# A change to a kernel

A Trainium2 kernel in raw Bass. Each change is traced through the code before it is run; then its result is given, and at the end why.

## The inputs

From the reference program:

~~~python
D_MODEL = 1024
BATCH = 1
SEQ = 512
DEPTH = 2
RMS_EPS = 1e-6
LN_EPS = 1e-5
N_EVEN = (DEPTH + 1) // 2
N_ODD = DEPTH // 2
GLA_WIDTH = D_MODEL // 2
GLA_HEADS = 4
GLA_DK = GLA_WIDTH // 2 // GLA_HEADS
GLA_DV = GLA_WIDTH // GLA_HEADS
GLA_KEY = GLA_HEADS * GLA_DK
GLA_GATE_RANK = 16
GLA_TAU = 16.0
GLA_CHUNK = 64
SGU_WIDTH = D_MODEL - GLA_WIDTH
SGU_GROUPS = 4
SGU_GROUP_DIM = SGU_WIDTH // SGU_GROUPS
SGU_CHUNK = 128
EVEN_SPLITS = (GLA_KEY, GLA_KEY, GLA_WIDTH, GLA_WIDTH, GLA_GATE_RANK, SGU_WIDTH, SGU_WIDTH)
EVEN_IN = sum(EVEN_SPLITS)
RWKV_WIDTH = D_MODEL // 2
RWKV_HEAD = 64
RWKV_HEADS = RWKV_WIDTH // RWKV_HEAD
RWKV_DECAY_RANK = 32
RWKV_AAA_RANK = 32
RWKV_GATE_RANK = 96
RWKV_GN_EPS = 64e-5
RWKV_SPLITS = (RWKV_WIDTH, RWKV_WIDTH, RWKV_WIDTH, RWKV_DECAY_RANK, RWKV_AAA_RANK, RWKV_GATE_RANK)
RWKV_IN = sum(RWKV_SPLITS)
CONV_WIDTH = D_MODEL - RWKV_WIDTH
CONV_KERNEL = 31
ODD_IN = RWKV_IN + 2 * CONV_WIDTH
D_FF = 4 * D_MODEL
~~~

The reference program's inputs, by name, type and shape:

~~~text
x: float32 [1, 512, 1024]
norm_mix: float32 [2, 1024]
norm_ffn: float32 [2, 1024]
w_up: float32 [2, 1024, 4096]
w_down: float32 [2, 4096, 1024]
norm_final: float32 [1024]
even_w_in: float32 [1, 1024, 2576]
even_w_out: float32 [1, 1024, 1024]
gla_w_alpha2: float32 [1, 16, 256]
gla_b_alpha: float32 [1, 256]
gla_norm: float32 [1, 512]
sgu_ln_g: float32 [1, 512]
sgu_ln_b: float32 [1, 512]
sgu_w: float32 [1, 4, 128, 128]
sgu_b: float32 [1, 4, 128]
odd_w_in: float32 [1, 1024, 2720]
odd_w_out: float32 [1, 1024, 1024]
rwkv_mu: float32 [1, 1696]
rwkv_w0: float32 [1, 512]
rwkv_w2: float32 [1, 32, 512]
rwkv_a0: float32 [1, 512]
rwkv_a2: float32 [1, 32, 512]
rwkv_g2: float32 [1, 96, 512]
rwkv_k_k: float32 [1, 512]
rwkv_k_a: float32 [1, 512]
rwkv_r_k: float32 [1, 8, 64]
rwkv_gn_g: float32 [1, 512]
rwkv_gn_b: float32 [1, 512]
conv_w: float32 [1, 31, 512]
conv_b: float32 [1, 512]
conv_ln_g: float32 [1, 512]
conv_ln_b: float32 [1, 512]
~~~

## The kernel

This version passes the check below. Parts that the changes do not touch are left out, as marked.

~~~python
import concourse.bass as bass
from concourse import mybir
from contextlib import ExitStack
import numpy as np
D = 1024
SEQ = 512
FF = 4 * D
P = 128
KD = D // P
TT = SEQ // P
GLA_CHUNK = 64
RW_CHUNK = 128
# ... lines 13 to 15 left out
EXP_HALF = float(np.exp(-0.5))
LEVELS = 7
COLUMN_HALVES = [slice(0, 64), slice(64, 128)]
# ... lines 19 to 34 left out
                  ("mu_r", 4), ("w0", 4), ("a0", 4), ("k_k", 4), ("k_a", 4), ("r_k", 4), ("gn_g", 4),
                  ("gn_b", 4), ("conv_b", 4), ("ln_g", 4), ("ln_b", 4), ("conv_w", 4 * TAPS)):
    COLS[_name] = (sum(n for _, n in COLS.values()), _n)
# ... lines 38 to 44 stand in the diff
NMASK = sum(n for _, n in MCOLS.values())
def build(nc, xT_in, weights, cols_in, mats_in, masks_in, sgu_ln_in, sgu_w_in, alpha_w_in, low_w_in, out):
    f32, f32r, u8 = mybir.dt.float32, mybir.dt.float32r, mybir.dt.uint8
    ALU, ACT, AX = mybir.AluOpType, mybir.ActivationFunctionType, mybir.AxisListType
    MUL, ADD, SUB = ALU.mult, ALU.add, ALU.subtract
    ctx = ExitStack()
    with ctx:
        def tensors(stack):
            def sb(name, shape, dt=f32):
                return stack.enter_context(nc.sbuf_tensor(name, shape, dt))
            return sb
        sb = tensors(ctx)
# ... lines 57 to 64 left out
        mats = sb("mats", [P, 3, P])
# ... lines 66 to 73 left out
        IDENT, ONES, BLK = mats[:, 0, :], mats[:, 1, :], mats[:, 2, :]
# ... lines 75 to 78 left out
        def mask(name, a=0, b=512):
            at = MCOLS[name][0]
            return masks[:, at + a:at + b]
# ... lines 82 to 118 left out
            S = sb("S", [P, 8, 2, P])
# ... lines 120 to 138 left out
        with ExitStack() as own:
# ... lines 140 to 144 left out
            bT = sb("bT", [P, SEQ])
# ... lines 146 to 150 left out
            AR = sb("AR", [P, 2, TT, 2, P])
            vtok = sb("vtok", [P, TT, P])
# ... lines 153 to 161 stand in the diff
            t_b = sb("t_b", [P, SEQ])
            t_c = sb("t_c", [P, SEQ])
# ... lines 164 to 181 left out
        ps = ctx.enter_context(nc.psum_tensor("ps", [P, 8, 512], f32))
        def bank(b, a=0, c=512):
            return ps[:, b, a:c]
# ... lines 185 to 190 left out
        def of_head(t, n, h2):
            return t[:, n, h2:h2 + 1].broadcast_to([P, 64])
        def of_tokens(t, n):
            return t[:, n:n + 1].broadcast_to([P, P])
        def as2(ap, B):
            return ap.rearrange("p (q b) -> p q b", b=B)
        sems = {}
        def s(name):
            if name not in sems:
# ... lines 200 to 211 stand in the diff
            if g < len(FIRST_BANKS):
                return FIRST_BANKS[g]
# ... lines 214 to 229 left out
        LN = ["st", "mv", "rs", "scaled", "gain"]
# ... lines 231 to 261 left out
        def taps_in(c, counts):
            ends = [sum(counts[:i + 1]) for i in range(len(counts))]
            return [[("taps", c, e - n, e)] if n else [] for n, e in zip(counts, ends)]
        ORDER1 = [("slice", t, q) for q in range(4) for t in (0, 2)] + [("stat",)] + quarters([4]) + [("spread",)] \
# ... lines 266 to 269 left out
            + [("dyn", 0, 1)] + quarters([15])[:3] + [("bonus", 0), ("slice", 15, 3)]
# ... lines 271 to 274 left out
        LEVEL_TAPS = {0: [5, 5, 2, 4, 1, 2, 3], 1: [5, 5, 2, 2, 1, 1, 3], 2: [5, 5, 2, 2, 1, 1, 3],
                      3: [1, 3, 5, 2, 5, 4, 5]}
        for c in range(CT):
# ... lines 278 to 283 left out
            taps = taps_in(c, LEVEL_TAPS[c] + ([left, 0, 0, 0] if c == 3 else
                                               [0, left // 2, left - left // 2, 0]))
            mid, end, late = [[] for _ in range(LEVELS)], [[] for _ in range(LEVELS)], []
            if c:
                for i, lv in enumerate((1, 2, 3, 4, 6)):
                    mid[lv] += [("post", c - 1, i)]
                    end[lv] += [("post_v", c - 1, i)]
            if c + 1 < CT:
                mid[1] += [("zw", c + 1)]
                mid[2] += [("za", c + 1)]
                end[2] += [("decay_v", c + 1, 0)]
                mid[3] += [("decay", c + 1, 1), ("ksq", c + 1)]
                end[3] += [("decay_v", c + 1, 1)]
                mid[4] += [("ks", c + 1), ("decay", c + 1, 2)]
                end[4] += [("ks_v", c + 1), ("decay_v", c + 1, 2), ("kn", c + 1), ("kn_v", c + 1)]
                end[5] += [("dyn", c + 1, 0)]
                late += [("dyn", c + 1, 1)]
            for i in range(6):
                ORDER1 += [("scores", c, i)] + fill(SCORE_N[c][i])
# ... lines 303 to 309 stand in the diff
                    ORDER1 += [("conv_sq",)]
                ORDER1 += [("st", c, n)] + (late if n == 0 else [])
                if c + 1 < CT and n == (3 if c == 2 else 2):
                    ORDER1 += [("bonus", c + 1)]
                ORDER1 += taps[LEVELS + n]
                if c == CT - 1 and n < 3:
                    ORDER1 += [("m", n)]
                if c == CT - 1 and n >= 1:
                    ORDER1 += [("conv_ln", n - 1)]
            ORDER1 += [("ysb", c)]
        ORDER1 += [("conv_ln", 3), ("post", CT - 1, 0), ("post_v", CT - 1, 0), ("conv_ln", 4), ("post", CT - 1, 1),
                   ("out", 0, 0, 3), ("post", CT - 1, 2), ("post_v", CT - 1, 2), ("out", 1, 0, 3), ("post", CT - 1, 3),
                   ("conv_ln", 5), ("post_v", CT - 1, 3), ("post", CT - 1, 4), ("post_v", CT - 1, 4),
                   ("m", 3), ("m", 4), ("m", 5), ("m", 6), ("m", 7)]
        ORDER1 += [("out", 0, 3, 7), ("out", 1, 3, 7), ("out", 0, 7, 8), ("out", 1, 7, 8)]
# ... lines 325 to 330 left out
        for at, step in enumerate(ORDER1):
# ... lines 332 to 335 left out
            coming = [other[0] for other in ORDER1[at + 1:at + 4]]
            if not scaled_yet or "dx" in coming:
# ... lines 338 to 341 left out
            for t in held:
                order += [("evac_a", t), ("evac_q", t)]
                if t == held[-1] and t < 14 and coming[:1] in (["slice"], ["taps"]):
# ... lines 345 to 348 left out
        ORDER1 = order
        order, pieces = [], []
        for step in ORDER1:
# ... lines 352 to 355 left out
        ORDER1 = order + pieces
# ... lines 357 to 361 left out
        def _(sp):
# ... lines 363 to 368 left out
            sp.dma_start(mats[:, :, :], mats_in).then_inc(s("mats_loaded"), 16)
# ... lines 370 to 405 left out
        def _(act):
            def cut_hi(n, i=None, j=0):
# ... lines 408 to 411 left out
                act.activation(w_hi[:, n % 2, :], w_raw[:, n % 2, :], ACT.Copy).then_inc(s("hi_done"), 1)
# ... lines 413 to 422 left out
            def spread(m):
                act.wait_ge(s("spread_done"), m + 1)
                act.activation(rn[:, :], bank(6), ACT.Copy).then_inc(s("rn_done"), 1)
            def h_cut(m, k):
# ... lines 427 to 430 left out
                act.activation(h_hi[:, k, :], x[:, k, :], ACT.Copy, scale=col(NORMS[m], k)).then_inc(s("h_hi_done"), 1)
# ... lines 432 to 471 left out
            def cut_hi_loop(n, i, per):
                act.wait_ge(s(f"raw_loaded{n % 2}"), i * 16 + 16 * (n // 2 + 1))
                act.wait_ge(s("gemm_done"), i * per + FIRST_TILE[n - 1])
                act.activation(w_hi[:, n % 2, :], w_raw[:, n % 2, :], ACT.Copy).then_inc(s("hi_done"), 1)
# ... lines 476 to 484 left out
            act.activation(w_hi[:, 0, 0:1024], w_raw[:, 0, 0:1024], ACT.Copy).then_inc(s("hi_done"), 1)
# ... lines 486 to 511 left out
            def tok(kind, half, t):
# ... lines 513 to 520 left out
                fn = {"v": ACT.Copy, "sv": ACT.Gelu_apprx_tanh, "u": ACT.Gelu_apprx_tanh, "g": ACT.Silu}[kind]
# ... lines 522 to 528 left out
            def ktok_(c):
                act.wait_ge(s("ktr_done"), c + 1)
                act.activation(k_tok[:, 2 * c:2 * c + 2, :], bank(4 + c).rearrange("p (t n) -> p t n", n=256),
                               ACT.Copy).then_inc(s("ktok_done"), 1)
# ... lines 533 to 535 left out
            def gla_o(t):
# ... lines 537 to 539 left out
                act.activation(o_sb.rearrange("p (a n) -> p a n", a=2), ps[:, 4:6, 0:256],
                               ACT.Copy).then_inc(s("osb_done"), 1)
                act.wait_ge(s("oms_done"), t + 1)
                act.activation(o_sd[:, t, :], o_ms[:, t, :], ACT.Sqrt, bias=EPS_RMS, scale=1.0 / P).then_inc(s("osd_done"), 1)
            def m_hi(kk, b, count, scale=1.0):
                act.wait_ge(s("mtr_done"), count)
                act.activation(M_HI0[kk], bank(b), ACT.Copy, scale=scale).then_inc(s("m_hi_done"), 1)
# ... lines 547 to 564 left out
            def evac_q(t):
                if t < 14:
                    i = [u for u in ROWS if u < 14].index(t)
                    act.wait_ge(s("psh_done"), i + 1)
                    act.wait_ge(s("zeroed"), 5)
                    act.wait_ge(*evacuated(g1(t) - 1))
                    act.activation(dsh[:, :], psh[:, i % 2, 1:SEQ + 1], ACT.Copy, scale=om_mu[:, i:i + 1])\
# ... lines 572 to 582 left out
            def cut(n, part):
# ... lines 584 to 587 left out
                i = act.activation(w_hi[:, n % 2, at], w_raw[:, n % 2, at], ACT.Copy)
# ... lines 589 to 612 left out
            def ks(c):
                act.wait_ge(s("ksum_done"), c + 1)
                act.activation(k_norm[:, :, :], bank(6, 0, 2 * TT).rearrange("p (n h) -> p n h", h=2),
# ... lines 616 to 625 stand in the diff
                        act.activation(dst[:, :, :], bank((2, 7, 2)[b]).rearrange("p (t n) -> p t n", n=P), ACT.Copy)\
                           .then_inc(s(name), 1)
            def tx(c, lv, b):
# ... lines 629 to 636 stand in the diff
            def u_(c, n):
                act.wait_ge(s("u_mm"), 4 * c + n + 1)
                act.activation(U[:, :], bank(2, 128, 256), ACT.Copy).then_inc(s("u_done"), 1)
            def ysb(c):
                act.wait_ge(s("y_mm"), 4 * c + 4)
                if c:
                    act.wait_ge(*post_step("ym", c - 1))
                act.activation(y[:, :], bank(7), ACT.Copy).then_inc(s("y_sb"), 1)
            def post(c, i):
# ... lines 646 to 660 left out
            def conv_ln(i):
# ... lines 662 to 670 left out
            def m(i):
# ... lines 672 to 675 left out
                else:
                    act.wait_ge(s("cs_done"), k - CT + 1)
# ... lines 678 to 684 stand in the diff
                    steps[name](*a)
            out_cuts(3, N_OUT1)
# ... lines 687 to 689 left out
        def _(pe):
# ... lines 691 to 708 left out
            def token_sums(src, start, stop):
                for t in range(TT):
                    mm = pe.matmul(ps[:, 2 + t, 0:1], src[:, t * P:t * P + P], ONES[:, 0:1], start=start, stop=stop)
                return mm
            def stat(m):
# ... lines 714 to 724 left out
                for t in range(TT):
                    mm = pe.matmul(ps[:, 7, t:t + 1], src[:, t * P:t * P + P], ONES[:, 0:1], start=True, stop=True)
                mm.then_inc(s("stat_done"), 1)
            def spread(m):
                pe.wait_ge(s("rrms_done"), m + 1)
                for t in range(TT):
                    mm = pe.matmul(bank(6, t * P, t * P + P), of_tokens(rrms, t), IDENT, start=True, stop=True)
# ... lines 732 to 851 left out
            def gla_o(t):
# ... lines 853 to 861 left out
                for h0 in range(0, 4, 2):
                    at = slice(P * (h0 // 2), P * (h0 // 2) + P)
                    for h in (h0, h0 + 1):
                        for e, to in enumerate(COLUMN_HALVES):
                            ah = 256 * (h % 2) + at.start + 64 * e
                            mm = pe.matmul(ps[to, 4 + h % 2, at], att[:, t % 2, ah:ah + 64], v_tok[:, t, P * h:P * h + P],
                                           start=True, stop=(2 * t + e == 0))
                    for h, hr in zip((h0, h0 + 1), COLUMN_HALVES):
                        for e, to in enumerate(COLUMN_HALVES):
                            n = 2 * t + e
                            if n:
                                mm = pe.matmul(ps[to, 4 + h % 2, at], q_dec[hr, h // 2, 64 * n:64 * n + 64],
# ... lines 874 to 885 left out
            def m_tr(src, i, b):
                for t in range(TT):
                    mm = pe.transpose(bank(b, P * t, P * t + P), src[:, t, P * i:P * i + P], IDENT)
# ... lines 889 to 945 left out
            def kn(c):
                pe.wait_ge(s("knorm_done"), c + 1)
                pe.wait_ge(s("kn_step"), 2 * c + 2)
                for n in range(TT):
                    for h2, r in enumerate(COLUMN_HALVES):
                        mm = pe.matmul(ps[r, 6, n * P:n * P + P], of_head(k_norm, n, h2), IDENT, start=True, stop=True)
                mm.then_inc(s("kn_mm"), 1)
            def bonus(c):
# ... lines 954 to 956 left out
            def scores(c, i):
                pe.wait_ge(*dyn_step("rt", c))
                for yy in range(2 * i, 2 * i + 2) if i < 4 else ():
                    n, h2 = yy // 2, yy % 2
                    r = slice(64 * h2, 64 * h2 + 64)
                    if yy >= 2:
                        pe.wait_ge(s("score_done"), 8 * c + yy - 1)
# ... lines 964 to 970 stand in the diff
                      .then_inc(s("score_mm"), 1)
# ... lines 972 to 979 stand in the diff
                    return
                if c:
                    pe.wait_ge(s("y_sb"), c)
                for b, src in enumerate((vT, bT, kT)):
                    if b == 2:
                        pe.wait_ge(s("vtok_done"), c + 1)
                    for n in range(TT):
                        mm = pe.transpose(bank((2, 7, 2)[b], P * n, P * n + P), src[:, n * P:n * P + P], IDENT)
                    mm.then_inc(s("tok_tr"), 1)
# ... lines 989 to 1020 stand in the diff
                    pe.wait_ge(s("u_done"), 4 * c + n)
                if n:
                    for h2, r in enumerate(COLUMN_HALVES):
                        for to in COLUMN_HALVES:
                            pe.matmul(ps[to, 2 + h2, 0:64], AR[r, c % 2, n, 0, to], Sp[r, :], start=True, stop=False)
                for h2 in range(2):
                    yy = 2 * n + h2
                    for to in COLUMN_HALVES:
                        mm = pe.matmul(ps[to, 2 + h2, 0:64], SC[:, yy, 256 + to.start:256 + to.stop],
                                       vtok[:, n, 64 * h2:64 * h2 + 64], start=(n == 0), stop=True)
                mm.then_inc(s("g_mm"), 1)
            def u_(c, n):
                pe.wait_ge(s("g_done"), 4 * c + n + 1)
                for h2 in range(2):
                    for to in COLUMN_HALVES:
                        mm = pe.matmul(ps[to, 2, 128 + 64 * h2:192 + 64 * h2], XT[:, 2 * n + h2, to],
                                       G[:, 64 * h2:64 * h2 + 64], start=True, stop=True)
                mm.then_inc(s("u_mm"), 1)
            def st(c, n):
# ... lines 1040 to 1042 left out
                if n < TT - 1:
                    for r in COLUMN_HALVES:
                        pe.matmul(ps[r, 2, 256:320], btok[:, n, r], U[:, r], start=True, stop=False)
                    for r in COLUMN_HALVES:
                        mm = pe.matmul(ps[r, 2, 256:320], ktok[:, n, r], vtok[:, n, r], start=False, stop=True)
                    mm.then_inc(s("s_mm"), 1)
                at = slice(n * P, n * P + P)
                if n:
                    for r in COLUMN_HALVES:
                        pe.matmul(ps[r, 7, at], Sp[r, :], AR[r, c % 2, n, 1, :], start=True, stop=False)
                for h2, r in enumerate(COLUMN_HALVES):
                    pe.matmul(ps[r, 7, at], U[:, r], SC[:, 2 * n + h2, 128:256], start=(n == 0), stop=False)
                for h2, r in enumerate(COLUMN_HALVES):
                    mm = pe.matmul(ps[r, 7, at], vtok[:, n, r], SC[:, 2 * n + h2, 384:512], start=False, stop=True)
                mm.then_inc(s("y_mm"), 1)
            def post(c, i):
# ... lines 1059 to 1068 left out
                if i == 3:
                    pe.wait_ge(*post_step("yrs", c))
                    pe.wait_ge(s("ysd_done"), c + 1)
                    for n in range(TT):
                        for h2, r in enumerate(COLUMN_HALVES):
                            mm = pe.matmul(ps[r, 7, n * P:n * P + P], of_head(y_norm, n, h2), IDENT, start=True, stop=True)
# ... lines 1075 to 1080 left out
            def conv_ln(i):
# ... lines 1082 to 1093 left out
                if i == 3:
                    pe.wait_ge(s("csd_done"), 1)
                    pe.wait_ge(s("conv_step"), CT + 1)
                    for n in range(TT):
                        mm = pe.matmul(bank(5, n * P, n * P + P), of_tokens(c_norm, n), IDENT, start=True, stop=True)
                    mm.then_inc(s("cn_mm"), 1)
            def out_(t, a, b):
# ... lines 1101 to 1106 left out
                    pe.wait_ge(s("m_lo_done"), 8 + i + 1)
                    for m, (w, r) in enumerate(cuts(n % 2, t * KD + k, k, M_HI1[k], M_LO1[k])):
                        mm = pe.matmul(bank(g % 2), w, r, start=(i == 0 and m == 0), stop=(i == KD - 1 and m == 2))
# ... lines 1110 to 1116 stand in the diff
            out_proj(N_OUT1 + 1, N_MLP1, M_HI1, M_LO1)
            mlp(1)
            stat(4)
            spread(4)
        @block.vector
        def _(dve):
            tt, stt, ts = dve.tensor_tensor, dve.scalar_tensor_tensor, dve.tensor_scalar
            F = lambda ap: ap.bitcast(f32)
            def norm(m):
# ... lines 1126 to 1128 left out
                else:
                    dve.wait_ge(s("stat_done"), m + 1)
                    ts(rms[:, :], ps[:, 7, 0:TT], 1.0 / D, 1e-6, MUL, ADD).then_inc(s("ms_done"), 1)
# ... lines 1132 to 1144 left out
            def add_square(m, k):
                dve.wait_ge(s("xsq_done"), 8 * (m - 1) + k + 1)
                tt(ssq[:, :], ssq[:, :], xsq[:, :], ADD).then_inc(s("ssq_step"), 1)
            def residual(n0, m):
                dve.wait_ge(s("gemm_done"), FIRST_TILE[n0] + 1)
                dve.memset(ssq[:, :], 0.0).then_inc(s("ssq_step"), 1)
                for k in range(KD):
                    g = FIRST_TILE[n0] + k
                    dve.wait_ge(s("gemm_done"), g + 1)
                    tt(x[:, k, :], x[:, k, :], bank(g % 2), ADD).then_inc(s(f"gemm_evac{g % 2}"), 1)
# ... lines 1155 to 1157 left out
            def mlp(layer):
# ... lines 1159 to 1161 left out
                for half in range(2):
# ... lines 1163 to 1181 left out
                    if half == 0:
                        dve.wait_ge(s("rn_done"), m)
                        with dve.Fori(0, 4) as i:
                            for j in range(2):
# ... lines 1186 to 1191 left out
                                tt(xk, xk, scaled[:, j, :], ADD).then_inc(s("x_half"), 1)
                        continue
                    for d in range(KD):
# ... lines 1195 to 1199 left out
                        tt(x[:, d, :], x[:, d, :], scaled[:, d % 2, :], ADD).then_inc(s("x_done"), 1)
# ... lines 1201 to 1214 left out
            for i, k in enumerate((2, 4, 6, 1, 3, 5, 7)):
# ... lines 1216 to 1218 left out
                tt(x_sq[:, 0, :], x_sq[:, 0, :], x_sq[:, k, :], ADD).then_inc(s("even_sum"), 1)
# ... lines 1220 to 1222 left out
            for name, (at, n) in MSRC.items():
                to, m = MCOLS[name]
# ... lines 1225 to 1235 left out
            def alr():
                dve.wait_ge(s("gemm_done"), 1)
                dve.wait_ge(s("rn_done"), 1)
                tt(alrT[:, :], rn[0:16, :], ps[0:16, 0, :], MUL).then_inc(s("alr_done"), 1)
# ... lines 1240 to 1272 left out
            def att_(t):
# ... lines 1274 to 1276 left out
                dve.copy_predicated(att[:, t % 2, 0:256], mask("gla", 0, 256), bank(6, 0, 256))
                dve.copy_predicated(att[:, t % 2, 256:512], mask("gla", 0, 256), bank(7, 0, 256))\
                   .then_inc(s("att_done"), 1)
            def kv(n):
                dve.wait_ge(s("kv_mm"), n + 1)
                for c in range(2):
# ... lines 1283 to 1285 left out
                    else:
                        dve.wait_ge(s("S_done"), 2 * (n - 1) + c + 1)
                        stt(S[:, n + 1, c, :], S[:, n, c, :], e_last[:, c, n:n + 1], src, MUL, ADD)\
                            .then_inc(s("S_done"), 1)
            def ln(t):
# ... lines 1291 to 1296 left out
                dve.wait_ge(*ln_step("st", t))
# ... lines 1298 to 1305 left out
                tt(sv[:, t, :], sv[:, t, :], sgu_ln[:, 1, :], ADD).then_inc(s("svn_done"), 1)
            def gla_o(t):
# ... lines 1308 to 1312 left out
                tt(half(o_sq), half(o_sb), ps[:, 4:6, 0:256], MUL)\
                    .then_inc(s("oq_done"), 1)
                dve.wait_ge(s("oq_done"), t + 1)
                dve.tensor_reduce(o_ms[:, t, :], o_sq.rearrange("p (h n) -> p h n", n=P), AX.X, ADD)\
# ... lines 1317 to 1329 left out
            def sgu(t):
# ... lines 1331 to 1333 left out
                for gg in range(4):
                    at = slice(P * gg, P * gg + P)
                    stt(u_tok[:, t, at], bank(3 - t % 2, P * gg, P * gg + P), col("sgu_b", gg), u_tok[:, t, at],
                        ADD, MUL).then_inc(s("ob_done"), 1)
# ... lines 1338 to 1351 left out
            def start():
                norm(2)
                ts(om_ka[:, :], cols[:, COLS["k_a"][0]:COLS["k_a"][0] + 4], -1.0, 1.0, MUL, ADD).then_inc(s("zeroed"), 1)
                for i, t in enumerate([u for u in ROWS if u < 14]):
                    one = ts(om_mu[:, i:i + 1], mu_col(t), -1.0, 1.0, MUL, ADD)
# ... lines 1357 to 1363 stand in the diff
            def evac_a(t):
                g = g1(t)
# ... lines 1366 to 1375 left out
            def evac_b(t):
                g = g1(t)
                if t < 14:
# ... lines 1379 to 1392 left out
                    dve.wait_ge(s("dsh_done"), i + 1)
                    dve.wait_ge(s("zeroed"), 3)
# ... lines 1395 to 1401 stand in the diff
                    dve.wait_ge(s("z_scaled"), c + 1)
                    dve.wait_ge(s("sgate_done"), c + 1)
                    tt(zpad[:, TAPS - 1:], sgate[:, :], zpad[:, TAPS - 1:], MUL).then_inc(s(f"gemm_evac{g % 2}"), 1)
            def decay(c, i):
                if i == 0:
# ... lines 1407 to 1410 left out
                    dve.tensor_tensor_scan(t_b[:, :], mask("reset128"), t_a[:, :], 0.0, MUL, ADD).then_inc(s("cum_step"), 1)
                    dve.wait_ge(s("cum_step"), 2 * c + 1)
                    b3 = t_b[:, :].rearrange("p (n t) -> p n t", t=P)
                    tt(t_c[:, :].rearrange("p (n t) -> p n t", t=P), b3, b3[:, :, 63:64].broadcast_to([P, TT, P]), SUB)\
# ... lines 1415 to 1430 left out
            def dyn(c, part):
                ar = AR[:, c % 2, :, :, :]
                n3 = lambda ap: ap.rearrange("p (n t) -> p n t", t=P)
                if part == 0:
# ... lines 1435 to 1441 left out
                    dve.wait_ge(s("zeroed"), 5)
                    ts(t_e[:, :], t_e[:, :], col("k_a", c), om_ka[:, c:c + 1], MUL, ADD).then_inc(s("dyn_step"), 1)
# ... lines 1444 to 1447 left out
                    tt(bT[:, :], t_f[:, :], t_c[:, :], MUL).then_inc(s("dyn_step"), 1)
# ... lines 1449 to 1457 left out
            def bonus(c):
                dve.wait_ge(s("bonus_mm"), c + 1)
                dve.wait_ge(*evacuated(g1(3 + 3 * c)))
                tt(ym[:, c, :], vT[:, :], bank(6), MUL).then_inc(s("bonus_done"), 1)
            def scores(c, i):
# ... lines 1463 to 1469 stand in the diff
                if i != 4:
                    return
# ... lines 1472 to 1494 stand in the diff
                at = 3 * c + n
                dve.wait_ge(s("dec_done"), c + 1)
# ... lines 1497 to 1505 left out
                if n or c:
                    dve.wait_ge(s("y_mm"), 4 * c + n)
                if n:
                    dve.wait_ge(s("y_mm"), 4 * c + n + 1)
                stt(Sp[:, :], bank(2, 256, 320), dec[:, c % 2, n:n + 1], Sd[:, :], MUL, ADD).then_inc(s("Sp_done"), 1)
            def post(c, i):
                if i == 0:
                    dve.wait_ge(s("ymean_mm"), c + 1)
                    stt(y[:, :], bank(7), -1.0 / 64, y[:, :], MUL, ADD).then_inc(s("post_step"), 1)
# ... lines 1515 to 1520 left out
                if i == 4:
                    dve.wait_ge(s("yg_done"), c + 1)
                    dve.wait_ge(s("bonus_done"), c + 1)
                    tt(y[:, :], y[:, :], ym[:, c, :], ADD).then_inc(s("post_step"), 1)
# ... lines 1525 to 1527 left out
            def taps(c, a, b):
                for j in range(a, b):
                    if j == 0:
                        dve.wait_ge(*evacuated(g1(15 + 2 * c)))
                        ts(cv[:, c, :], zpad[:, 0:SEQ], col("conv_w", TAPS * c), col("conv_b", c), MUL, ADD)\
                            .then_inc(s("tap_done"), 1)
                    else:
                        dve.wait_ge(s("tap_done"), TAPS * c + j)
                        stt(cv[:, c, :], zpad[:, j:j + SEQ], col("conv_w", TAPS * c + j), cv[:, c, :], MUL, ADD)\
                            .then_inc(s("tap_done"), 1)
            def conv_ln(i):
                if i == 1:
                    dve.wait_ge(s("cmean_mm"), 1)
                    for c in range(CT):
                        stt(cv[:, c, :], bank(4), -1.0 / 512, cv[:, c, :], MUL, ADD).then_inc(s("conv_step"), 1)
# ... lines 1543 to 1548 left out
                        tt(cv[:, c, :], cv[:, c, :], bank(5), MUL).then_inc(s("conv_step"), 1)
            def m(i):
                k = M_TILES[i]
# ... lines 1552 to 1558 stand in the diff
            residual(N_OUT1, 3)
            mlp(1)
            norm(4)
def _both(w, a, b):
    t = np.stack([w[:, a], w[:, b]])
# ... lines 1564 to 1569 left out
def _weights(i):
# ... lines 1571 to 1594 left out
    return np.ascontiguousarray(np.stack(out))
def _cols(i):
    c = np.zeros((P, NCOL), np.float32)
    def put(name, v):
        at, n = COLS[name]
        c[:, at:at + n] = v
    v = lambda a: a.reshape(-1, P).T
    mu = i["rwkv_mu"][0]
    put("norm_mix0", v(i["norm_mix"][0])), put("norm_mix1", v(i["norm_mix"][1]))
    put("norm_ffn0", v(i["norm_ffn"][0])), put("norm_ffn1", v(i["norm_ffn"][1]))
    put("norm_final", v(i["norm_final"]))
    put("b_alpha", v(i["gla_b_alpha"][0])), put("gla_norm", v(i["gla_norm"][0]))
    put("sgu_b", i["sgu_b"][0].T)
    low0, low1 = mu[1536:1600], mu[1600:1696]
    put("mu_low", np.stack([np.concatenate([low0, low0]), np.concatenate([low1, low1[:32]])]).T)
    put("mu_r", v(mu[0:512])), put("mu_k", v(mu[512:1024])), put("mu_v", v(mu[1024:1536]))
    put("w0", v(i["rwkv_w0"][0])), put("a0", v(i["rwkv_a0"][0]))
    put("k_k", v(i["rwkv_k_k"][0])), put("k_a", v(i["rwkv_k_a"][0])), put("r_k", v(i["rwkv_r_k"][0].reshape(-1)))
    put("gn_g", v(i["rwkv_gn_g"][0])), put("gn_b", v(i["rwkv_gn_b"][0]))
    put("conv_b", v(i["conv_b"][0])), put("ln_g", v(i["conv_ln_g"][0])), put("ln_b", v(i["conv_ln_b"][0]))
    put("conv_w", i["conv_w"][0].reshape(TAPS, CT, P).transpose(2, 1, 0).reshape(P, CT * TAPS))
    return c
def _masks():
    p, t = np.arange(P)[:, None], np.arange(P)[None, :]
    m = np.zeros((P, NSRC), np.float32)
    def put(name, v):
        at, n = MSRC[name]
        m[:, at:at + n] = v
    put("gla", (p // 64 == t // 64) & (p <= t))
# ... lines 1624 to 1634 stand in the diff
    from concourse.bass_utils import run_bass_kernel_spmd as run
    i = {k: np.asarray(v) for k, v in inputs.items()}
    xT = np.ascontiguousarray(i["x"][0].T.reshape(KD, P, SEQ).transpose(1, 0, 2))
    p, t = np.arange(P)[:, None], np.arange(P)[None, :]
    mats = np.stack([p == t, p == p + 0 * t, p // 64 == t // 64], 1).astype(np.float32)
    sgu_ln = np.ascontiguousarray(np.broadcast_to(np.stack([i["sgu_ln_g"][0], i["sgu_ln_b"][0]]), (P, 2, 512)))
    sgu_w = np.ascontiguousarray(i["sgu_w"][0].transpose(2, 0, 1))
    low_w = np.zeros((P, 2, 512), np.float32)
    low_w[0:32, 0], low_w[32:64, 0], low_w[0:96, 1] = i["rwkv_w2"][0], i["rwkv_a2"][0], i["rwkv_g2"][0]
    arrays = {"xT": xT, "weights": _weights(i), "cols": _cols(i), "mats": mats, "masks": _masks(), "sgu_ln": sgu_ln,
              "sgu_w": sgu_w, "alpha_w": np.ascontiguousarray(i["gla_w_alpha2"][0]), "low_w": low_w}
# ... lines 1646 to 1651 left out
    return np.ascontiguousarray(r.results[0]["outT"].transpose(1, 0, 2).reshape(D, SEQ).T).reshape(1, SEQ, D)
~~~

## The check

Each version is built for the chip and then run in the instruction-level simulator with its race detector on. The run must end, and the outputs must be finite and agree with the reference within bounds. A version can fail by a data race, a semaphore race, a deadlock, NaN or inf, wrong values, a read of memory that it has not written, or a refusal by the build. The simulator fills memory that was never written with NaN and refuses most reads of bytes that still belong to an earlier tile.

## Change 1, to the kernel above

~~~diff
--- before.py
+++ after.py
@@ -38,7 +38,7 @@
 NCOL = sum(n for _, n in COLS.values())
 MSRC, MCOLS = {}, {}
 for _name, _n, _times in [("gla", 128, 2), ("score", 256, 2), ("reset64", 128, 4), ("reset128", 128, 4)] \
-        + [(f"lvl{a}{lv}", 64, 4) for lv in range(LEVELS) for a in ("X", "XT")]:
+        + [(f"lvlX{lv}", 32, 4) for lv in range(LEVELS - 1)] + [(f"lvlXT{lv}", 32, 8) for lv in range(LEVELS - 1)]:
     MSRC[_name] = (sum(n for _, n in MSRC.values()), _n)
     MCOLS[_name] = (sum(n for _, n in MCOLS.values()), _n * _times)
 NSRC = sum(n for _, n in MSRC.values())
@@ -153,9 +153,11 @@
             btok = sb("btok", [P, TT, P])
             ktok = sb("ktok", [P, TT, P])
             SC = sb("SC", [P, 8, 512])
-            X = sb("X", [P, 8, P])
             XT = sb("XT", [P, 8, P])
-            TX = sb("TX", [P, 8, P])
+            xc = sb("xc", [P, 8, 64])
+            xtc = sb("xtc", [P, 8, 64])
+            txc = sb("txc", [P, 8, 64])
+            ident64 = sb("ident64", [P, 64])
             low0 = sb("low0", [P, SEQ])
             low1 = sb("low1", [P, SEQ])
             t_a = sb("t_a", [P, SEQ])
@@ -200,12 +202,17 @@
                 sems[name] = ctx.enter_context(nc.semaphore(name))
             return sems[name]
         block = ctx.enter_context(nc.Block())
-        def half_of(t, b, B, side):
-            v = t[:, :, :].rearrange("p y (q h b) -> p (y q) h b", h=2, b=B)
-            q = P // (2 * B)
-            return v[:, 4 * b * q:4 * (b + 1) * q, side, :]
-        def half_of_one(t, yy, B, side):
-            return t[:, yy, :].rearrange("p (q h b) -> p q h b", h=2, b=B)[:, :, side, :]
+        def sides(t, a, b, B, side):
+            v = t[:, a:b, :].rearrange("p y (q h b) -> p (y q) h b", h=2, b=B)
+            return v[:, :, side, :]
+        def side_of_one(t, r, yy, B, side):
+            return t[r, yy, :].rearrange("p (q h b) -> p q h b", h=2, b=B)[:, :, side, :]
+        def tx_bank(lv, b):
+            return (2, 3)[b] if lv % 2 else (4, 5)[b]
+        def x_bank(lv, b):
+            return (4, 5)[b] if lv % 2 else (3, 2)[b]
+        def xt_bank(lv):
+            return tx_bank(lv, 0)
         SIDE_BY_SIDE = [FIRST_TILE[n] + t for n in (N_MLP0, N_MIX1, N_MLP1) for t in range(2)]
         FIRST_BANKS = [0, 1, 1, 4, 4, 5, 5, 0, 0, 1, 0, 4, 5]
         def gb(g):
@@ -303,7 +310,10 @@
             ORDER1 += taps[0]
             for lv in range(1, LEVELS):
                 ORDER1 += [("tx", c, lv, 0), ("tx", c, lv, 1)] + mid[lv] + fill(LEVEL_N[c][lv - 1])
-                ORDER1 += [("dx", c, lv, 0), ("dx", c, lv, 1)] + end[lv] + taps[lv]
+                ORDER1 += [("dx", c, lv, 0), ("dx", c, lv, 1)]
+                if lv < LEVELS - 1:
+                    ORDER1 += [("dxt", c, lv)]
+                ORDER1 += end[lv] + taps[lv]
             for n in range(TT):
                 ORDER1 += [("g", c, n)] + fill(STATE_N[c][2 * n]) + [("u", c, n)] + fill(STATE_N[c][2 * n + 1])
                 if c == CT - 1 and n == 3:
@@ -616,10 +626,15 @@
                                ACT.Sqrt).then_inc(s("knorm_done"), 1)
             def scores(c, i):
                 if i == 0:
+                    act.wait_ge(s("ident64_done"), 1)
                     if c:
-                        act.wait_ge(s("y_mm"), 4 * c)
-                    for t in (X, XT):
-                        act.activation(t[:, :, :], mats[:, 0:1, :].broadcast_to([P, 8, P]), ACT.Copy).then_inc(s("x_id"), 1)
+                        act.wait_ge(s("xt_upd"), 5 * c)
+                        act.wait_ge(s("tx_mm"), 12 * c)
+                        act.wait_ge(s("dx_mm"), 12 * c)
+                        act.wait_ge(s("xt_diag"), 2 * c)
+                    for t in (xc, xtc):
+                        act.activation(t[:, :, :], ident64[:, :].rearrange("p (y n) -> p y n", y=1).broadcast_to([P, 8, 64]),
+                                       ACT.Copy).then_inc(s("x_id"), 1)
                 if i == 5:
                     for b, (dst, name) in enumerate(((vtok, "vtok_done"), (btok, "btok_done"), (ktok, "ktok1_done"))):
                         act.wait_ge(s("tok_tr"), 3 * c + b + 1)
@@ -629,8 +644,26 @@
                 B = 1 << lv
                 at = (c * 6 + lv - 1) * 2 + b
                 act.wait_ge(s("tx_mm"), at + 1)
-                act.activation(half_of(TX, b, B, 0), as2(bank(2 + b, 0, 256), B), ACT.Copy)\
-                   .then_inc(s("tx_done"), 1)
+                if lv == LEVELS - 1:
+                    act.activation(txc[64:128, 4 * b:4 * b + 4, :],
+                                   ps[64:128, tx_bank(lv, b), 0:256].rearrange("p (y n) -> p y n", n=64), ACT.Copy)\
+                       .then_inc(s("tx_done"), 1)
+                else:
+                    act.activation(sides(txc, 4 * b, 4 * b + 4, B, 0), as2(bank(tx_bank(lv, b), 0, 128), B), ACT.Copy)\
+                       .then_inc(s("tx_done"), 1)
+            def dx(c, lv, b):
+                if lv < LEVELS - 1:
+                    return
+                if b == 0:
+                    act.wait_ge(s("xt_upd"), 5 * c + 5)
+                    if c:
+                        act.wait_ge(s("y_mm"), 4 * c)
+                    act.activation(XT[0:64, :, 0:64], xtc[0:64, :, :], ACT.Copy).then_inc(s("xt_diag"), 1)
+                    act.activation(XT[64:128, :, 64:128], xtc[64:128, :, :], ACT.Copy).then_inc(s("xt_diag"), 1)
+                act.wait_ge(s("dx_mm"), 12 * c + 10 + b + 1)
+                act.activation(XT[0:64, 4 * b:4 * b + 4, 64:128],
+                               ps[0:64, x_bank(lv, b), 0:256].rearrange("p (y n) -> p y n", n=64), ACT.Copy)\
+                   .then_inc(s("xt_last"), 1)
             def g_(c, n):
                 act.wait_ge(s("g_mm"), 4 * c + n + 1)
                 act.activation(G[:, :].rearrange("p (a n) -> p a n", a=2), ps[:, 2:4, 0:64], ACT.Copy).then_inc(s("g_done"), 1)
@@ -678,7 +711,7 @@
                 act.wait_ge(*evacuated(g1(21)))
                 act.activation(M_HI1[k], M_SRC1[k], ACT.Copy).then_inc(s("m_hi_done"), 1)
             steps = {"stat": lambda: norm(2), "spread": lambda: spread(2), "evac_q": evac_q, "low": low, "cut": cut, "zw": zw, "za": za, "decay": decay, "ksq": ksq, "ks": ks,
-                     "scores": scores, "tx": tx, "g": g_, "u": u_, "ysb": ysb, "post": post, "conv_ln": conv_ln,
+                     "scores": scores, "tx": tx, "dx": dx, "g": g_, "u": u_, "ysb": ysb, "post": post, "conv_ln": conv_ln,
                      "conv_sq": conv_sq, "m": m}
             for name, *a in ORDER1:
                 if name in steps:
@@ -964,7 +997,7 @@
                     elif yy == 1:
                         pe.wait_ge(s("bonus_done"), c + 1)
                     elif c:
-                        pe.wait_ge(s("xt_upd"), 12 * c)
+                        pe.wait_ge(s("xt_last"), 2 * c)
                     ar = AR[r, c % 2, n, :, :].rearrange("p a n -> p (a n)")
                     pe.matmul(bank(5 + yy % 2, 0, 256), bT[r, n * P:n * P + P], ar, start=True, stop=True)
                     pe.matmul(bank(5 + yy % 2, 256, 512), kT[r, n * P:n * P + P], ar, start=True, stop=True)\
@@ -972,8 +1005,8 @@
                 for n in range(TT) if i == 4 else ():
                     for h2, r in enumerate(COLUMN_HALVES):
                         for to in COLUMN_HALVES:
-                            mm = pe.matmul(ps[to, 3 + h2, 64 * n:64 * n + 64], AR[r, c % 2, n, 0, to],
-                                           bT[r, n * P:n * P + P:2], start=True, stop=True)
+                            mm = pe.matmul(ps[to, 3 + h2, 32 * n:32 * n + 32], AR[r, c % 2, n, 0, to],
+                                           bT[r, n * P + to.start:n * P + to.stop:2], start=True, stop=True)
                 if i == 4:
                     mm.then_inc(s("L_mm"), 1)
                 if i < 5:
@@ -989,32 +1022,50 @@
             def tx(c, lv, b):
                 B = 1 << lv
                 if lv == 1:
-                    pe.wait_ge(s("x_init"), 2 * c + 2)
+                    pe.wait_ge(s("x_init"), 4 * c + 2)
                     pe.wait_ge(s("ktok1_done"), c + 1)
                 else:
-                    pe.wait_ge(s("xt_upd"), (6 * c + lv - 2) * 2 + b + 1)
+                    pe.wait_ge(s("x_upd"), (5 * c + lv - 2) * 2 + b + 1)
                 for yy in range(4 * b, 4 * b + 4):
-                    for r in COLUMN_HALVES:
-                        mm = pe.matmul(as2(ps[r, 2 + b, 64 * (yy % 4):64 * (yy % 4) + 64], B), SC[:, yy, r],
-                                       half_of_one(X, yy, B, 0), start=True, stop=True)
+                    at = yy % 4
+                    if lv == LEVELS - 1:
+                        mm = pe.matmul(ps[64:128, tx_bank(lv, b), 64 * at:64 * at + 64], SC[0:64, yy, 64:128], xc[0:64, yy, :],
+                                       start=True, stop=True)
+                    else:
+                        for r in COLUMN_HALVES:
+                            mm = pe.matmul(as2(ps[r, tx_bank(lv, b), 32 * at:32 * at + 32], B), SC[r, yy, r],
+                                           side_of_one(xc, r, yy, B, 0), start=True, stop=True)
                 mm.then_inc(s("tx_mm"), 1)
             def dx(c, lv, b):
                 B = 1 << lv
                 pe.wait_ge(s("tx_done"), (6 * c + lv - 1) * 2 + b + 1)
+                if lv == 1:
+                    pe.wait_ge(s("x_init"), 4 * c + 4)
+                else:
+                    pe.wait_ge(s("xt_upd"), 5 * c + lv - 1)
                 for yy in range(4 * b, 4 * b + 4):
-                    at = 64 * (yy % 4)
-                    if lv < LEVELS - 1:
+                    at = yy % 4
+                    if lv == LEVELS - 1:
+                        mm = pe.matmul(ps[0:64, x_bank(lv, b), 64 * at:64 * at + 64], txc[64:128, yy, :], xtc[64:128, yy, :],
+                                       start=True, stop=True)
+                    else:
                         for r in COLUMN_HALVES:
-                            pe.matmul(as2(ps[r, 4 + b, at:at + 64], B), XT[:, yy, r], half_of_one(TX, yy, B, 0),
-                                      start=True, stop=True)
+                            mm = pe.matmul(as2(ps[r, x_bank(lv, b), 32 * at:32 * at + 32], B), xtc[r, yy, :],
+                                           side_of_one(txc, r, yy, B, 0), start=True, stop=True)
+                mm.then_inc(s("dx_mm"), 1)
+            def dxt(c, lv):
+                B = 1 << lv
+                pe.wait_ge(s("tx_done"), (6 * c + lv - 1) * 2 + 2)
+                for yy in range(8):
                     for r in COLUMN_HALVES:
-                        mm = pe.matmul(as2(ps[r, 4 + b, 256 + at:320 + at], B), TX[:, yy, r], half_of_one(XT, yy, B, 1),
-                                       start=True, stop=True)
-                mm.then_inc(s("dx_mm"), 1)
+                        mm = pe.matmul(as2(ps[r, xt_bank(lv), 32 * yy:32 * yy + 32], B), txc[r, yy, :],
+                                       side_of_one(xtc, r, yy, B, 1), start=True, stop=True)
+                mm.then_inc(s("dxt_mm"), 1)
             def g_(c, n):
                 if n == 0:
-                    pe.wait_ge(s("xt_upd"), 12 * (c + 1))
-                    pe.wait_ge(s("tx_done"), 12 * (c + 1))
+                    pe.wait_ge(s("xt_last"), 2 * (c + 1))
+                    pe.wait_ge(s("xt_diag"), 2 * (c + 1))
+                    pe.wait_ge(s("zeroed"), 6)
                     pe.wait_ge(s("ktok1_done"), c + 1)
                 else:
                     pe.wait_ge(s("Sp_done"), 3 * c + n)
@@ -1110,7 +1161,7 @@
                 if b == KD:
                     mm.then_inc(s("gemm_done"), 1)
             steps = {"slice": slice_, "stat": lambda: stat(2), "spread": lambda: spread(2), "zw": zw, "za": za, "ks": ks, "kn": kn,
-                     "bonus": bonus, "scores": scores, "tx": tx, "dx": dx, "g": g_, "u": u_, "st": st, "post": post, "conv_ln": conv_ln, "out": out_}
+                     "bonus": bonus, "scores": scores, "tx": tx, "dx": dx, "dxt": dxt, "g": g_, "u": u_, "st": st, "post": post, "conv_ln": conv_ln, "out": out_}
             for name, *a in ORDER1:
                 if name in steps:
                     steps[name](*a)
@@ -1357,7 +1408,9 @@
                 one.then_inc(s("zeroed"), 1)
                 dve.memset(psh[:, :, 0:1], 0.0).then_inc(s("zeroed"), 1)
                 dve.memset(SC[:, :, :], 0.0).then_inc(s("zeroed"), 1)
-                dve.memset(TX[:, :, :], 0.0).then_inc(s("zeroed"), 1)
+                dve.memset(txc[:, :, :], 0.0).then_inc(s("zeroed"), 1)
+                dve.memset(XT[64:128, :, 0:64], 0.0).then_inc(s("zeroed"), 1)
+                tt(ident64[:, :], IDENT[:, 0:64], IDENT[:, 64:128], ADD).then_inc(s("ident64_done"), 1)
             def started():
                 dve.wait_ge(s("spread_done"), 3)
                 dve.memset(zpad[:, 0:TAPS - 1], 0.0).then_inc(s("zeroed"), 1)
@@ -1395,7 +1448,7 @@
                     stt(dst[:, :], psh[:, i % 2, 0:SEQ], mu_col(t), dsh[:, :], MUL, ADD).then_inc(s(f"gemm_evac{g % 2}"), 1)
                 elif t % 2 == 1:
                     c = (t - 15) // 2
-                    dve.wait_ge(s("zeroed"), 6)
+                    dve.wait_ge(s("zeroed"), 7)
                     if c:
                         dve.wait_ge(s("tap_done"), TAPS * c)
                     tt(zpad[:, TAPS - 1:], rn[:, :], bank(gb(g)), MUL).then_inc(s("z_scaled"), 1)
@@ -1463,7 +1516,7 @@
                 if i == 0:
                     if c:
                         dve.wait_ge(s("y_mm"), 4 * c)
-                    dve.wait_ge(s("zeroed"), 6)
+                    dve.wait_ge(s("zeroed"), 7)
                 for yy in range(2 * i, 2 * i + 2) if i < 4 else ():
                     dve.wait_ge(s("score_mm"), 8 * c + yy + 1)
                     dve.copy_predicated(SC[:, yy, :], mask("score"), bank(5 + yy % 2)).then_inc(s("score_done"), 1)
@@ -1472,23 +1525,25 @@
                 dve.wait_ge(s("L_mm"), c + 1)
                 dve.wait_ge(s("x_id"), 2 * c + 2)
                 dve.wait_ge(s("score_done"), 8 * c + 8)
-                q4 = lambda ap: ap.rearrange("p (y q) -> p y q", q=64)
+                q4 = lambda ap: ap.rearrange("p (y q) -> p y q", q=32)
                 for h2 in range(2):
-                    xx = X[:, h2:8:2, :].rearrange("p y (q h) -> p y q h", h=2)[:, :, :, 0]
-                    dve.copy_predicated(xx, q4(mask("lvlX0", 0, 256)), q4(bank(3 + h2, 0, 256)))
-                for b in range(2):
-                    lt = SC[:, 4 * b:4 * b + 4, 0:P].rearrange("p y (q h) -> p y q h", h=2)[:, :, :, 1]
-                    xt = XT[:, 4 * b:4 * b + 4, :].rearrange("p y (q h) -> p y q h", h=2)[:, :, :, 1]
-                    dve.copy_predicated(xt, q4(mask("lvlXT0", 0, 256)), lt).then_inc(s("x_init"), 1)
+                    xx = xc[:, h2:8:2, :].rearrange("p y (q h) -> p y q h", h=2)[:, :, :, 0]
+                    dve.copy_predicated(xx, q4(mask("lvlX0", 0, 128)), q4(bank(3 + h2, 0, 128))).then_inc(s("x_init"), 1)
+                for r in COLUMN_HALVES:
+                    lt = SC[r, :, r].rearrange("p y (q h) -> p y q h", h=2)[:, :, :, 1]
+                    xt = xtc[r, :, :].rearrange("p y (q h) -> p y q h", h=2)[:, :, :, 1]
+                    dve.copy_predicated(xt, q4(mask("lvlXT0", 0, 256))[r], lt).then_inc(s("x_init"), 1)
             def dx(c, lv, b):
                 B = 1 << lv
-                at = (6 * c + lv - 1) * 2 + b
-                dve.wait_ge(s("dx_mm"), at + 1)
                 if lv < LEVELS - 1:
-                    dve.copy_predicated(half_of(X, b, B, 0), as2(mask(f"lvlX{lv}", 0, 256), B),
-                                        as2(bank(4 + b, 0, 256), B))
-                dve.copy_predicated(half_of(XT, b, B, 1), as2(mask(f"lvlXT{lv}", 0, 256), B),
-                                    as2(bank(4 + b, 256, 512), B)).then_inc(s("xt_upd"), 1)
+                    dve.wait_ge(s("dx_mm"), (6 * c + lv - 1) * 2 + b + 1)
+                    dve.copy_predicated(sides(xc, 4 * b, 4 * b + 4, B, 0), as2(mask(f"lvlX{lv}", 0, 128), B),
+                                        as2(bank(x_bank(lv, b), 0, 128), B)).then_inc(s("x_upd"), 1)
+            def dxt(c, lv):
+                B = 1 << lv
+                dve.wait_ge(s("dxt_mm"), 5 * c + lv)
+                dve.copy_predicated(sides(xtc, 0, 8, B, 1), as2(mask(f"lvlXT{lv}", 0, 256), B),
+                                    as2(bank(xt_bank(lv), 0, 256), B)).then_inc(s("xt_upd"), 1)
             def st(c, n):
                 if n == TT - 1:
                     return
@@ -1552,7 +1607,7 @@
                 dve.wait_ge(s("m_hi_done"), KD + i + 1)
                 tt(M_LO1[k], M_SRC1[k], F(M_HI1[k]), SUB).then_inc(s("m_lo_done"), 1)
             steps = {"stat": start, "spread": started, "evac_a": evac_a, "evac_b": evac_b, "decay_v": decay, "ks_v": ks, "kn_v": kn, "dyn": dyn, "bonus": bonus, "scores": scores,
-                     "dx": dx, "st": st, "post_v": post, "taps": taps, "conv_ln": conv_ln, "m": m}
+                     "dx": dx, "dxt": dxt, "st": st, "post_v": post, "taps": taps, "conv_ln": conv_ln, "m": m}
             for name, *a in ORDER1:
                 if name in steps:
                     steps[name](*a)
@@ -1624,11 +1679,11 @@
     put("score", np.concatenate([p < t, p <= t], 1))
     put("reset64", t % GLA_CHUNK != 0)
     put("reset128", t % P != 0)
-    for lv in range(LEVELS):
-        B = 1 << lv
-        pair = (np.arange(64) // B)[None, :]
-        put(f"lvlX{lv}", (p // (2 * B) == pair) & (p % (2 * B) >= B))
-        put(f"lvlXT{lv}", (p // (2 * B) == pair) & (p % (2 * B) < B))
+    for lv in range(LEVELS - 1):
+        B, q = 1 << lv, p % 64
+        pair = (np.arange(32) // B)[None, :]
+        put(f"lvlX{lv}", (q // (2 * B) == pair) & (q % (2 * B) >= B))
+        put(f"lvlXT{lv}", (q // (2 * B) == pair) & (q % (2 * B) < B))
     return m
 def kernel(**inputs):
     import concourse.bacc as bacc
~~~

### Trace

1. Hunks in order.
   - Masks: `lvlX{lv}` becomes 32 wide ×4, `lvlXT{lv}` 32 wide ×8, for levels 0 to 5.
   - Buffers: `X` and `TX` go; `xc`, `xtc`, `txc` [P, 8, 64] and `ident64` [P, 64] arrive.
   - Helpers: `sides`, `side_of_one`, `tx_bank`, `x_bank`, `xt_bank`.
   - Order: a `dxt` step after the two `dx` steps for levels 1 to 5.
   - ACT: `scores` fills `xc`/`xtc` from `ident64`; `tx` copies to `txc`; a new `dx` builds `XT` at level 6 (`xt_diag`, `xt_last`).
   - PE: `scores` waits on `xt_last`; the L products shrink to 32 columns; `tx`, `dx`, `dxt` use the bank helpers and `x_upd`, `xt_upd`; `g_` has new waits.
   - DVE: new memsets, `ident64`, `zeroed` 6 → 7, `x_init` 4 per c, split `dx`/`dxt`.
   - `_masks`: the new pair masks.

2. Masks and shapes. `mask("lvlX0", 0, 128)` is 32*4 = 128 wide, and `q4` gives [P, 4, 32]. `xx` is `xc[:, h2:8:2, :]` at even columns, also [P, 4, 32]. `lvlXT0` is 256 wide, giving [P, 8, 32], cut by `[r]` to match `xtc[r, :, :]` at odd columns. For level 5, B = 32: `sides(xc, 0, 4, 32, 0)` gives 4 blocks of 32, 128 elements, the same as `bank(..., 0, 128)`. `_masks` uses `q = p % 64`, so each half of the partitions sees its own 64×64 block. The shapes close.

3. Operands. `side_of_one(xc, r, yy, B, 0)` and `SC[r, yy, r]` share partitions r; the output is `ps[r, ...]`, 32 columns. At level 6 `SC[0:64, yy, 64:128]` and `xc[0:64, yy, :]` lie on 0-63, with output on 64-127. The Trainium skill takes the row tile from the input start and the column tile from the output start, each at 0/32/64/96, so this is legal. ACT and DVE may read PSUM.

4. Who writes the new names first? `ident64` is the sum of two halves of IDENT, so every partition carries its one at p % 64. It follows `norm(2)` in `start`; how that orders `mats` is in left-out lines. ACT waits `ident64_done` 1. `txc` is zeroed before any ACT copy: the DVE score step waits `zeroed` 7, and level 1 reaches ACT through DVE's `x_init`. Side 1 of `txc` is never written by levels 1 to 5 at that level, but sides written at earlier levels are masked away, or multiply as in the former `TX`. `XT` diagonals, the top right block and the zeroed bottom left cover all of it; `g_` waits `xt_last`, `xt_diag`, `zeroed` 6.

5. `zeroed` counts: om_ka 1, om_mu 2, psh 3, SC 4, txc 5, XT 6, zpad 7. The waits for 7 are reachable, and the 3 and 5 waits still cover their writers.

6. Level 1, c = 0. PE `scores(0, 4)` put L in banks 3 and 4. DVE reads both before `x_init` 2. `tx(0, 1, 0)` waits `x_init` 2 and `ktok1_done` 1, so bank 2 (token transposes) is free; b = 1 uses bank 3. ACT copies, `tx_done` 1 and 2. `dx` waits `x_init` 4, which follows `score_done` 8, so banks 4 and 5 are free. `dxt(0, 1)` writes bank 2 columns 0-255 after `tx_done` 2, so ACT has left bank 2.

7. Level 2. `tx(0, 2, 0)` writes bank 4 and waits `x_upd` (0+0)*2+0+1 = 1, the read of bank 4. b = 1 writes bank 5 and waits 2, the read of bank 5. `dx(0, 2, 0)` writes `x_bank(2, 0)` = 3, `dx(0, 2, 1)` writes `x_bank(2, 1)` = 2. Both wait `xt_upd` 1, so DVE has left bank 2 after level 1's `dxt`. `dxt(0, 2)` writes bank 4 after `tx_done` 4. All closed.

8. Level 3: does the wait of `tx` still match the bank? `return (2, 3)[b] if lv % 2 else (4, 5)[b]` gives `tx_bank(3, 0)` = 2. The wait is `pe.wait_ge(s("x_upd"), (5 * c + lv - 2) * 2 + b + 1)` = (1)*2+0+1 = 3. `x_upd` 3 is the end of DVE `dx(0, 2, 0)`, which read bank 3. Bank 2 holds the result of `dx(0, 2, 1)`, read by the DVE copy that raises `x_upd` to 4. So `tx(0, 3, 0)` may write bank 2 columns 0-127 while `as2(bank(x_bank(2, 1), 0, 128), B)`, the same columns, has not been read.

9. Does another wait order the pair? PE's program after `dx(0, 2, 1)` is `dxt(0, 2)`, which waits only `tx_done` 4, an ACT count reached before. Then come `end[2]` (`decay_v`, no PE step of that name) and `taps` (DVE), then `tx(0, 3, 0)`. Its remaining operands are `SC` and `xc`, with no further wait. DVE's read waits `dx_mm` 4 and nothing later on PE waits for it before `tx(0, 3, 1)`, whose count is 4. The reordering lines are partly left out, but the steps they show being inserted are `evac_a`/`evac_q`, not PE waits. The pair is unordered.

10. How likely is contact? DVE goes from `dx(0, 2, 0)` straight into `dx(0, 2, 1)`, so the moment `x_upd` becomes 3 releases PE, DVE is just starting on bank 2. The Trainium skill says a TensorE write and a VectorE read in the same bank and quadrant at once are a collision, and hardware does not arbitrate. A happens-before detector needs no overlap in time.

11. Other even-to-odd steps: for c = 3, `tx(c, 5, 0)` has wait (5c+3)*2+1, the end of level 4's b = 0 in bank 3, yet writes bank 2, which level 4's b = 1 still holds. The same hole. Odd-to-even steps (3 to 4, 5 to 6) pair bank 4 with 4 and 5 with 5, so they close.

12. Remaining places. Level 6: `tx` in 4 and 5 after `x_upd` of level 5; `dx` in 3 and 2 after `xt_upd` 5c+5; ACT reads with `dx_mm` 12c+11 and 12c+12. `g_` uses banks 2 and 3 after `xt_last` 2(c+1). The `txc` rewrite at level 2 is behind `tx_mm`, which follows `dxt` of level 1 on PE, and matmuls complete in program order. The `xc`/`xtc` refill for c > 0 waits `xt_upd` 5c, `tx_mm` 12c, `dx_mm` 12c, `xt_diag` 2c, covering all readers. Counts are all reachable, so no cycle shows.

13. Weighing: shapes, masks, first writes and counts close. One fault stands: from level 3 of c = 0, PE's write to bank 2 is not ordered after DVE's read of the same bytes, because the swapped `(3, 2)[b]` does not match the per-half wait of `tx`. It holds on every schedule as a missing order, so a data race on PSUM bank 2 is the forecast.

Verdict before the run: it fails with a data race (chance of passing: 4 in 100).

### Result

The version failed with a data race.

~~~text
PsumBankConflict: PSUM bank conflict (core 0): PE WRITE(ps) and the earlier DVE READ(ps) both use PSUM bank 2, partitions 0-31, and nothing orders them: the earlier instruction is DVE instruction #435 and engine PE is only synchronized with DVE instructions through #434.
Prior Instruction I-8017 : DVE CopyPredicated wait:S[dx_mm]>=4 out=[dt.float32@xc_set+256:[[512, 128], [8, 32], [1, 4]]] in=[dt.uint8@masks_set+2048:[[4096, 128], [1, 128]], dt.float32@ps_set+1024:[[4096, 128], [1, 128]]]  update:S[x_upd]++1
Current Instruction I-3893 :  PE Matmult wait:S[x_upd]>=3 out=[dt.float32@ps_set+1024:[[4096, 64], [1, 32]]] in=[dt.float32@xc_set:[[512, 64], [16, 4], [1, 8]], dt.float32@SC_set:[[4096, 64], [1, 64]]] start_tensor_calc=True stop_tensor_calc=True tile_size=(64, 64) tile_position=(0, 0) 
~~~

## Trying a fix

Steps 8 and 11 found it: PE I-3893 is `tx(0, 3, 0)` with `x_upd` 3, while DVE I-8017 is `dx(0, 2, 1)`, raising 4, on bank 2. The swapped `(3, 2)[b]` is at fault; a repair must pair halves with banks, without adding waits.

~~~diff
--- before.py
+++ after.py
@@ -211,5 +211,5 @@
             return (2, 3)[b] if lv % 2 else (4, 5)[b]
         def x_bank(lv, b):
-            return (4, 5)[b] if lv % 2 else (3, 2)[b]
+            return (4, 5)[b] if lv % 2 else (2, 3)[b]
         def xt_bank(lv):
             return tx_bank(lv, 0)
~~~

Each `tx` half now writes the bank whose read its own `x_upd` count covers, at levels 3 and 5 for every `c`. The new risk is `dx(c, lv, 0)` entering bank 2 after the previous `dxt`, but its `xt_upd` wait covers that read. Bank 3 is freed by `tx_done`; level 6 and `g_` stay ordered through `xt_last`. No count changes. A second fault at a later level or in left-out lines remains the main doubt. Chance of passing: 86 in 100.

The patched version passed the check.

The run confirms that the exchanged banks remove the conflict and that no second fault stops the simulated check; the patched version was not run on a chip. The patch cures the fault: no wait is added and no overlap given up. "must pair halves with banks, without adding waits" is too strong: raising the `x_upd` count of half 0 of `tx` at odd levels would also serve.

## Why change 1 failed

The deciding rule comes from the code and the message: a wait frees the banks read by the last copy it counts and by the copies counted before it, and no bank whose copy comes later. Before the change, `tx` kept banks `2 + b` and `dx` `4 + b`, so the halves never crossed. The Trainium skill adds that a TensorE write during a VectorE read of one bank and quadrant raises `PSUM_COLLISION` and mostly spoils the read, so a chip could be harmed (not run).

The trace in hindsight. The forecast was right, by the real cause. Step 8 decided it, and step 9 excluded any other wait; both hold, and the message agrees with them. Step 10 says too much about timing: `x_upd` 3 releases PE at that moment only if PE already stands at the wait of `tx(0, 3, 0)`, and PE first has to issue `dx(0, 2, 1)` and `dxt(0, 2)`. The missing order does not depend on it.

Step 4 left the order of `mats` before `ident64` to left-out lines, and step 9 left the reordering lines open; the message settles step 9. Step 11's repeat at level 5 was not reached, since the first run stopped at level 3; in the patched version `x_bank(4, 0)` is 2, so it is gone. The pass also supports the closings of steps 5 to 7 and 12 in the simulator, with banks 2 and 3 of the even levels' `dx` exchanged.

To carry over. When a change rotates PSUM banks by level and half, tabulate for each half the banks that its waits have released against the bank it writes next; a swapped pair can leave a count reachable but too low for the bank that is written.
